# A change to a kernel

A Trainium2 kernel in raw Bass. Each change is traced through the code before it is run; then its result is given, and at the end why.

## The inputs

From the reference program:

~~~python
D_MODEL = 2048
BATCH = 1
SEQ = 256
DEPTH = 1
PLE_DIM = 256
CHUNK = 128
SGU_GROUPS = 8
SGU_GROUP_DIM = 128
SGU_WIDTH = SGU_GROUPS * SGU_GROUP_DIM
SB_HEADS = 8
SB_HEAD_DIM = 128
SB_WIDTH = SB_HEADS * SB_HEAD_DIM
Q_BLOCK = 128
FFN_HIDDEN = ((8 * D_MODEL + 3 * 256 - 1) // (3 * 256)) * 256
EPS = 1e-6
IN_COLS = 2 * SGU_WIDTH + 3 * SB_WIDTH + 2 * D_MODEL
N_MEM = 256
D_MIX = D_MODEL
D_CONV = 3 * D_MIX // 8
D_POOL = 3 * D_MIX // 8
D_XATT = D_MIX // 4
CONV_HEAD_DIM = 128
CONV_HEADS = D_CONV // CONV_HEAD_DIM
CONV_WIDTH = 3
POOL_WINDOWS = (2, 4, 8, 16)
POOL_GROUPS = len(POOL_WINDOWS)
POOL_GROUP_DIM = D_POOL // POOL_GROUPS
XATT_HEADS = 4
XATT_HEAD_DIM = D_XATT // XATT_HEADS
D_FF = ((8 * D_MODEL // 3 + 255) // 256) * 256
FFN_CONV_WIDTH = 3
D_IN = 3 * D_CONV + D_POOL + D_XATT
_drawn_inputs = setup_inputs
def setup_inputs(seed=0):
    out = dict(first_inputs(seed))
    for name, value in second_inputs(seed + 1).items():
        if name != "x":
            out[name + "_2"] = value
    return out
def setup_inputs(seed=0):
    import zlib
    import numpy as np
    out = dict(_drawn_inputs(seed))
    spreads = {}
    factors = {'sgu_norm_g': 4.246,
     'q_norm_g': 6.023,
     'k_norm_g': 6.213,
     'ple_norm_g': 6.022,
     'g_mem_2': 8.0,
     'pool_scale_2': 8.798,
     'ffn_conv_b_2': 26.861,
     'g_ffn_2': 5.13}
    for name, (base, spread) in spreads.items():
        noise = np.random.default_rng([zlib.crc32(name.encode()), seed]).standard_normal(out[name].shape)
        drawn = base * np.exp(spread * noise) if base else spread * noise
        out[name] = __import__('jax').numpy.asarray(drawn.astype(out[name].dtype))
    for name, factor in factors.items():
        out[name] = (out[name] * factor).astype(out[name].dtype)
    return out
~~~

## The kernel

This version passes the check below. Parts that the changes do not touch are left out, as marked.

~~~python
from contextlib import ExitStack
import numpy as np
import concourse.bass as bass
from concourse import mybir
P = 128
T = 256
D = 2048
FF = 5632
KF = FF // P
# ... lines 10 to 16 stand in the diff
ACT = mybir.ActivationFunctionType
F32 = mybir.dt.float32
# ... lines 19 to 25 stand in the diff
COL = {}
for _name, _n in GAINS:
    COL[_name] = sum(n for _, n in GAINS[:len(COL)])
NCONST = sum(n for _, n in GAINS)
POOL_TILES = ((0, 0), (0, 1), (1, 0), (1, 1), (1, 2), (2, 1), (2, 2))
MIX_ORDER = (12, 14, 0, 6, 8, 10, 2, 4)
class Queue:
    def __init__(self, sem):
        self.sem = sem
# ... lines 35 to 37 left out
    def wait(self, tokens):
        for token in tokens:
            if token is None:
                continue
            if isinstance(token, list):
                self.wait(token)
                continue
            sem, value = token
            if self.waited.get(sem.name, 0) < value:
                self.waited[sem.name] = value
                self.ops.append(lambda e, s=sem, v=value: e.wait_ge(s, v))
    def do(self, fn, *tokens):
        self.wait(tokens)
        self.n += 1
        self.ops.append(lambda e: fn(e).then_inc(self.sem, 1))
        return (self.sem, self.n)
    def plain(self, fn, *tokens):
        self.wait(tokens)
        self.ops.append(fn)
# ... lines 57 to 59 left out
class Loads:
    def __init__(self, queue):
        self.queue = queue
        self.count = {}
    def load(self, sem, dst, src, *tokens):
        self.count[sem.name] = self.count.get(sem.name, 0) + 16
        self.queue.plain(lambda e: e.dma_start(dst, src).then_inc(sem, 16), *tokens)
        return (sem, self.count[sem.name])
class Parts:
    def __init__(self, hi, lo, n):
        self.hi = hi
        self.lo = lo
        self.ready = [None] * n
# ... lines 73 to 75 left out
        self.after = after
# ... lines 77 to 79 left out
def two_block_kernel(nc, t, out):
    with ExitStack() as ctx:
        def sem(name):
            return ctx.enter_context(nc.semaphore(name))
# ... lines 84 to 88 left out
        def view(name, shape, offset, dt=F32):
            return nc.alloc_sbuf_tensor_at(name, shape, dt, offset=offset)
        ps = ctx.enter_context(nc.psum_tensor("ps", [P, 8, 512], F32))
# ... lines 92 to 96 left out
        o_b = reserve(90112)
# ... lines 98 to 105 left out
        assert NCONST * 4 <= 2560 and place[0] <= nc.sbuf_usable_end
        raw = view("raw", [P, RAW, G], o_raw)
        wh = view("wh", [P, RING, G], o_wh, FR)
        wl = view("wl", [P, RING, G], o_wl, FR)
        X = view("X", [P, 2, D], o_x)
        cst = view("cst", [P, NCONST + 1], o_c)
        mats_r = view("mats", [P, 3, P], o_m, FR)
        mats = mats_r[:].bitcast(F32)
        stat = view("stat", [P, 64], o_r)
        part = view("part", [P, T], o_r + 2048)
        small = view("small", [P, 64], o_s)
        tmp = view("tmp", [P, 2048], o_t)
        ident = view("ident", [P, P], o_i)
        Y = view("Y", [P, 1024], o_y)
        Z = view("Z", [P, 1024], o_z)
        YQ = Y.rearrange("p (q g c j) -> p q g c j", q=4, g=2, c=4)
        ZT = Z.rearrange("p (a g c j) -> p c g a j", a=4, g=2, c=4)
        ZA = Z.rearrange("p (a e) -> p a e", a=4)
        TA = tmp[:, 0:1024]
        ST = TA.rearrange("p (b c) -> p b c", b=2)
        TB = tmp[:, 1024:2048]
        strict = mats[:, 2, :]
        SUMS = stat[:, 0:8].rearrange("p (b n) -> p b n", b=2)
        HS = stat[:, 8:16]
        HV = stat[:, 16:24]
        HW = stat[:, 24:32]
        HR = stat[:, 32:40]
        RT = small[:, 0:2]
        RTM = small[:, 2:4]
# ... lines 135 to 140 stand in the diff
        SW = small[:, 48:64]
        mx = small[:, 24:26]
        nb = small[:, 26:28]
        sums = small[:, 28:30]
        rinv = small[:, 30:32]
        def parts(name, off_hi, off_lo, n):
            return Parts(view(name + "_hi", [P, n, T], off_hi, FR), view(name + "_lo", [P, n, T], off_lo, FR), n)
        h1 = parts("h1", o_a, o_a + 16384, 16)
        x1g = parts("x1g", o_a, o_a + 16384, 16)
        x2g = parts("x2g", o_a, o_a + 16384, 16)
        x4g = parts("x4g", o_a, o_a + 16384, 16)
        K = 1024
        U = view("U", [P, 8, T], o_b)
        VS = view("VS", [P, 2, 1024], o_b + 8 * K)
        WS = view("WS", [P, 8, P], o_b + 16 * K)
# ... lines 156 to 161 stand in the diff
        mats_in = view("mats_in", [P, 3, P], o_b + 73 * K)
        tri = view("tri", [P, P], o_b + 72 * K)
        SG = view("SG", [P, 8, 2, 512], o_b)
        merged = parts("merged", o_b, o_b + 16 * K, 16)
        ya = parts("ya", o_b + 32 * K, o_b + 40 * K, 8)
        yb = parts("yb", o_b + 48 * K, o_b + 56 * K, 8)
        QN = view("QN", [P, 8, T], o_b + 64 * K)
        KN = view("KN", [P, 8, T], o_b + 72 * K)
        VA = view("VA", [P, 2, 1024], o_b + 80 * K)
        act1 = parts("act1", o_b, o_b + 44 * K, KF)
        act2 = parts("act2", o_b, o_b + 44 * K, KF)
        x3g = parts("x3g", o_b, o_b + 16 * K, 16)
        MR = view("MR", [P, 16, T], o_b + 32 * K)
        mix = parts("mix", o_b + 32 * K, o_b + 48 * K, 16)
        mg = parts("mg", o_b + 48 * K, o_b + 64 * K, 16)
        PR = view("PR", [P, 2, T], o_b + 80 * K)
        pp = parts("pp", o_b + 82 * K, o_b + 84 * K, 2)
        Z1 = view("Z1", [P, 10, T], o_b + 64 * K)
        KX = view("KX", [P, 4, T], o_a + 28 * K)
        VX = view("VX", [P, 2, 512], o_b + 80 * K)
        Z2 = view("Z2", [P, 12, T], o_a)
# ... lines 183 to 193 stand in the diff
        sp = Queue(sem("s_sp"))
        pe = Queue(sem("s_pe"))
        act = Queue(sem("s_act"))
# ... lines 197 to 203 stand in the diff
        granules = []
        todo = {}
        def at(step, fn):
            todo.setdefault(step, []).append(fn)
        def gemm_chunk(src, kind, operand, order, after=None, index=0, bank=None, between=()):
            chunk = Chunk(kind, after)
# ... lines 210 to 216 left out
            for i, k0 in enumerate(order):
                for fn in (f for j, f in between if j == i):
                    fn()
                granules.append((chunk, src[index, i], operand, k0, i == 0, i == len(order) - 1))
# ... lines 221 to 226 left out
        def banks(chunk):
            b = chunk.bank
            return ps[:, b, :], ps[:, b + 1, :]
        def fold(sq, first, *tokens):
            k = dve.do(lambda e: e.tensor_tensor(sq[:, 0:512], sq[:, 0:512], sq[:, 512:1024], ALU.add), *tokens)
            if first:
                return dve.do(lambda e: e.tensor_tensor(part[:], sq[:, 0:T], sq[:, T:2 * T], ALU.add), k,
                              part_tok.get("pe"), part_tok.get("inv"))
            k = dve.do(lambda e: e.tensor_tensor(sq[:, 0:T], sq[:, 0:T], sq[:, T:2 * T], ALU.add), k)
            return dve.do(lambda e: e.tensor_tensor(part[:], part[:], sq[:, 0:T], ALU.add), k)
        def norm_sum(p_tok, norm):
            for b in range(2):
                norm["sum"] = pe.do(lambda e, b=b: e.matmul(ps[:, 6, b:b + 1], part[:, b * P:(b + 1) * P],
                                                            one, start=True, stop=True), p_tok, bank_free[6])
            part_tok["pe"] = norm["sum"]
        def norm_end(step, norm):
            rt = norm["rt"]
            def root():
                v = dve.do(lambda e: e.tensor_scalar(vt, ps[:, 6, 0:2], 1.0 / D, EPS, ALU.mult, ALU.add), norm["sum"])
                bank_free[6] = v
                norm["v"] = act.do(lambda e: e.activation(rt, vt, ACT.Sqrt), v)
            def invert():
                norm["tok"] = inverse(rt, vt, wt, norm["v"])
                part_tok["inv"] = norm["tok"]
            at(step, root)
            at(step + 1, invert)
        def squares(n, tok, norm):
            for b in range(2):
                norm["sq"] = act.do(lambda e, b=b: e.activation(TB[:, 512 * b:512 * b + 512],
                                                                X[:, b, 512 * n:512 * n + 512], ACT.Square,
                                                                accum_out=SUMS[:, b, n:n + 1]),
                                    tok, part_tok.get("tb"))
            part_tok["tb"] = norm["sq"]
        def rows_root(norm):
            k = dve.do(lambda e: e.tensor_reduce(vt, SUMS, AX_X, ALU.add), norm["sq"])
            v = dve.do(lambda e: e.tensor_scalar(vt, vt, 1.0 / D, EPS, ALU.mult, ALU.add), k)
# ... lines 263 to 271 left out
        def spread(step, j, src, src_tok, gname, dest, free, norm, gap=4):
            got = {}
            def first():
                got["hi"] = []
                for c in range(4 * j, 4 * j + 4):
                    got["hi"].append(act.do(lambda e, c=c: e.activation(dest.hi[:, c, :], src[:, c, :], ACT.Copy,
                                                                        scale=gain(gname, c)), src_tok(), free()))
# ... lines 279 to 293 left out
        part_tok = {}
# ... lines 295 to 299 left out
        turned = {"n": 0, "y": [], "z": []}
        def turn(src, *tokens):
            n = turned["n"]
            turned["n"] += 1
            for b in range(2):
                done = dve.do(lambda e, b=b: e.transpose(YQ[:, :, b].rearrange("p q c j -> p c q j"),
                                                         src[:, b, :].rearrange("p (c q j) -> p c q j", c=4, q=4)),
                              *tokens, turned["y"])
            there = moves.load(s_rows[n % 2], rows_out[n % 2], Y[:], done)
            for q in range(4):
                back = moves.load(s_turn[n % 4], ZA[32 * q:32 * q + 32],
                                  rows_out[n % 2, :, 256 * q:256 * q + 256].rearrange("(a i) e -> i a e", a=4),
                                  there, turned["z"])
            turned["y"] = there
            turned["rows"] = done
            return back
        def split_turned(dest, c, tok):
            for h in range(2):
                hi_, lo_ = (tiles(x[:, c:c + 4, :])[:, :, h] for x in (dest.hi, dest.lo))
                hi = act.do(lambda e, o=hi_, h=h: e.copy(o, ZT[:, :, h]), tok)
                lo = dve.do(lambda e, o=lo_, i=hi_, h=h: e.tensor_tensor(o, ZT[:, :, h], i.bitcast(F32), ALU.subtract), hi)
            turned["z"] = lo
            for k in range(c, c + 4):
                dest.ready[k] = lo
        def turn_now(src, tok, bk):
            for c in range(4):
                for b in range(2):
                    at_ = (c % 2) * T + b * P
                    done = pe.do(lambda e, c=c, b=b, at_=at_: e.transpose(
                        ps[:, bk + c // 2, at_:at_ + P], src[:, b, c * P:(c + 1) * P], ident[:]),
                        tok, bank_free[bk], bank_free[bk + 1], got_mats["ident"])
            return done
        def turned_tile(bk, c):
            return ps[:, bk + c // 2, (c % 2) * T:(c % 2 + 1) * T]
        def tiles(x):
            return x.rearrange("p c (g a j) -> p c g a j", g=2, a=4)
        def unfold(s, n, tok, gname, dest, free, norm):
            g = {}
            xs = X[:, :, 512 * n:512 * n + 512]
            soon = n == 3 and norm is not norm4
            def a():
                squares(n, tok, norm)
                if not soon:
                    g["t"] = turn(xs, tok)
            def b():
                if soon:
                    g["t"] = turn_now(xs, tok, 6)
                for i in range(4):
                    c = 4 * n + i
                    src = turned_tile(6, i) if soon else ZT[:, i:i + 1]
                    as_src = (lambda v, c=c: v[:, c, :]) if soon else (lambda v, c=c: tiles(v[:, c:c + 1, :]))
                    hi = act.do(lambda e, c=c, s=src, f=as_src: e.activation(f(dest.hi), s, ACT.Copy, scale=gain(gname, c)),
                                g["t"], free())
                    if soon and i % 2 == 0:
                        first = (c, src, as_src)
                        continue
                    for c, src, as_src in ((first, (c, src, as_src)) if soon else ((c, src, as_src),)):
                        for h in range(1 if soon else 2):
                            half = (lambda v: v) if soon else (lambda v, h=h: v[:, 0, h])
                            dest.ready[c] = dve.do(lambda e, c=c, s=src, f=as_src, h=half: e.scalar_tensor_tensor(
                                h(f(dest.lo)), h(s), gain(gname, c), h(f(dest.hi).bitcast(F32)), ALU.mult, ALU.subtract),
                                hi)
                if soon:
                    bank_free[6] = bank_free[7] = [hi, dest.ready[c]]
                else:
                    turned["z"] = [hi, dest.ready[c]]
# ... lines 366 to 370 left out
        def residual(gname, dest, norm, free, n):
            def after(s, chunk):
                tok = [dve.do(lambda e, b=b: e.tensor_tensor(
                    X[:, b, 512 * n:512 * n + 512], banks(chunk)[b], X[:, b, 512 * n:512 * n + 512], ALU.add),
                    chunk.done, got_mats["x"]) for b in range(2)]
                chunk.drained = list(tok)
                unfold(s, n, tok, gname, dest, free, norm)
            return after
        st_tok = {}
        norm1 = {"rt": RT}
        norm2 = {"rt": RT}
        norm3 = {"rt": RT}
        norm4 = {"rt": RT}
        normm = {"rt": RTM}
# ... lines 385 to 392 stand in the diff
        pe.wait([t_zero, t_one])
        for i in range(WARM):
            pe.plain(lambda e: e.matmul(ps[:, 0, 0:P], warm[:], warm[:], start=True, stop=True))
# ... lines 396 to 407 stand in the diff
            sq = TB if j % 2 == 0 else TA
            g = {}
            def a():
                g["sq"] = act.do(lambda e: e.activation(sq, XT[:, 4 * j:4 * j + 4, :].rearrange("p k t -> p (k t)"),
                                                        ACT.Square), t_x[2 * j + 1], sq_tok.get(j - 2))
            def b():
                sq_tok[j] = part_tok["tb"] = fold(sq, j == 0, g["sq"], sq_tok.get(j - 1))
# ... lines 415 to 419 left out
        def constants():
            act.wait([got_mats["cst"]])
            dve.wait([got_mats["cst"]])
            got_mats["mats"] = act.do(lambda e: e.copy(mats_r[:], mats_in[:]), got_mats["raw"])
            got_mats["gq"] = dve.do(lambda e: e.tensor_scalar(gqs, gain("gq", 0), float(P) ** -0.5, None, ALU.mult))
# ... lines 425 to 428 left out
        def after_vsgu(n):
            def after(s, chunk):
# ... lines 431 to 434 left out
                def z():
                    for b in range(2):
                        tok.append(act.do(lambda e, b=b: e.activation(VS[:, b, sl], banks(chunk)[b],
                                                                      ACT.Gelu_apprx_tanh, scale=RT[:, b:b + 1]),
# ... lines 439 to 443 left out
                def a():
                    g["sq"] = act.do(lambda e: e.activation(TA.rearrange("p (b c) -> p b c", b=2), VS[:, :, sl],
                                                            ACT.Square), tok)
                def b():
                    k = dve.do(lambda e: e.tensor_reduce(ss, TA.rearrange("p (g c) -> p g c", c=P), AX_X, ALU.add),
                               g["sq"])
                    g["s"] = dve.do(lambda e: e.tensor_scalar(sv, ss, 1.0 / P, EPS, ALU.mult, ALU.add), k)
# ... lines 451 to 465 left out
        def after_u(n):
            def after(s, chunk):
                rows = rows1[n]
                g = {}
                def a():
                    g["u"] = [act.do(lambda e, b=b: e.activation(rows[:, b, :], banks(chunk)[b], ACT.Gelu_apprx_tanh,
                                                                 scale=RT[:, b:b + 1]), chunk.done, norm1["tok"])
# ... lines 473 to 494 left out
        bank_free = {4: None, 5: None, 6: None, 7: None}
        def sgu_pair(step, q):
            bk = 6 + q % 2
# ... lines 498 to 505 left out
            def b():
                g["y"] = []
                for i in range(2):
                    gg = 2 * q + i
                    m = TA[:, i * T:(i + 1) * T].rearrange("p (b t) -> p b t", b=2)
                    tok = dve.do(lambda e, i=i, gg=gg, m=m: e.scalar_tensor_tensor(
# ... lines 512 to 519 left out
            def d():
                tok = dve.do(lambda e: e.tensor_tensor(ya.lo[:, 2 * q:2 * q + 2, :], U[:, 2 * q:2 * q + 2, :],
# ... lines 522 to 527 left out
        def after_qk(dst, g_ap, n):
            def after(s, chunk):
                rows = rows1[n]
# ... lines 531 to 536 left out
                    k = dve.do(lambda e: e.tensor_reduce(HS, TB.rearrange("p (g c) -> p g c", c=P), AX_X, ALU.add), g["sq"])
# ... lines 538 to 568 left out
        def after_va(n):
            def after(s, chunk):
                sl = slice(512 * n, 512 * n + 512)
                tok = [act.do(lambda e, b=b: e.activation(VA[:, b, sl], banks(chunk)[b], ACT.Copy,
                                                          scale=RT[:, b:b + 1]), chunk.done) for b in range(2)]
# ... lines 574 to 600 left out
        def head(step, h):
            base = 384 + 768 * (h % 2)
# ... lines 603 to 628 left out
                g["lo"] = dve.do(lambda e: e.tensor_tensor(TL[:], LM, TH[:].bitcast(F32), ALU.subtract), g["hi"])
            def f3():
                pe.wait([g["lo"], bank_free[5]])
# ... lines 632 to 667 left out
        def after_ub(n):
            def after(s, chunk):
                tok = [dve.do(lambda e, b=b: e.tensor_tensor(ST[:, b, :], banks(chunk)[b], SG[:, 4 + n, b, :], ALU.mult),
# ... lines 671 to 702 left out
        def after_ffn1(n):
            def after(s, chunk):
                g = {}
                h0 = T * (n % 2)
                def z():
                    g["s"] = [act.do(lambda e, b=b: e.activation(ST[:, b, h0:h0 + T], banks(chunk)[b][:, 0:T], ACT.Silu,
                                                                 scale=RT[:, b:b + 1]),
# ... lines 710 to 751 left out
        def after_ple(n):
            def after(s, chunk):
                def a():
                    tok = [dve.do(lambda e, b=b: e.tensor_tensor(ST[:, b, :], banks(chunk)[b], ST[:, b, :], ALU.mult),
# ... lines 756 to 759 left out
                    xt = st_tok["free"] = dve.do(lambda e: e.tensor_tensor(xs, xs, ST, ALU.add), tok)
# ... lines 761 to 768 left out
        def after_z(name, uses, scale, norm):
            def after(s, chunk):
# ... lines 771 to 776 left out
                def c():
                    z_tok[name] = []
                    turned["z"] = []
                    for i, (what, j) in enumerate(uses):
                        if what == "u":
                            tok = conv_tok[j] = dve.do(lambda e, i=i, j=j: e.tensor_tensor(
                                tiles(CU[:, j:j + 1, :]), ZT[:, 2 * i:2 * i + 1], ZT[:, 2 * i + 1:2 * i + 2], ALU.mult),
                                g["t"])
                        elif what == "cb":
                            for h in range(2):
                                tok = dve.do(lambda e, i=i, j=j, h=h: e.tensor_tensor(
# ... lines 788 to 814 left out
        def after_vx(s, chunk):
            kv_tok["v"] = [act.do(lambda e, b=b: e.activation(VX[:, b, :], banks(chunk)[b], ACT.Copy,
                                                              scale=RTM[:, b:b + 1]), chunk.done, normm["tok"])
# ... lines 818 to 883 left out
        def pool_tile(step, i):
# ... lines 885 to 887 left out
            def a():
                k0 = dve.do(lambda e: e.tensor_tensor(W1[:, 1:], v[:, 1:], v[:, 0:T - 1], ALU.add),
# ... lines 890 to 893 left out
            def widen(which):
                for f in which:
                    src, dst, sh = g["at"]
# ... lines 897 to 901 left out
            def a3():
                src = g["at"][0]
                inv16 = cst[:, COL["inv16"] + 16 * i:COL["inv16"] + 16 * i + 16]
                k2 = dve.do(lambda e: e.tensor_tensor(scr, src[:, 0:16], inv16, ALU.mult), g["k"])
                k3 = dve.do(lambda e: e.scalar_tensor_tensor(v[:, 16:], src[:, 16:], gain("inv", i), v[:, 16:],
                                                             ALU.mult, ALU.subtract), g["k"])
                g["v"] = [k3, dve.do(lambda e: e.tensor_tensor(v[:, 0:16], scr, v[:, 0:16], ALU.subtract), k2)]
                pt_tok[i] = g["v"]
            def b():
                g["hi"] = act.do(lambda e: e.copy(pool.hi[:, i, :], v), g["v"], kv_last.done)
            def c():
                pool.ready[i] = dve.do(lambda e: e.tensor_tensor(pool.lo[:, i, :], v, pool.hi[:, i, :].bitcast(F32),
                                                                 ALU.subtract), g["hi"])
# ... lines 915 to 921 left out
        def conv_taps(step, j):
            g = {}
            def a():
                g["o"] = act.do(lambda e: e.activation(CW[:, j, :], CU[:, j, :], ACT.Copy, scale=gain("conv", 12 + j)),
                                conv_tok[j])
            def b():
                o = dve.do(lambda e: e.scalar_tensor_tensor(CW[:, j, 1:], CU[:, j, 0:T - 1], gain("conv", 6 + j),
                                                            CW[:, j, 1:], ALU.mult, ALU.add), g["o"])
                conv_tok[j] = dve.do(lambda e: e.scalar_tensor_tensor(CW[:, j, 2:], CU[:, j, 0:T - 2], gain("conv", j),
                                                                      CW[:, j, 2:], ALU.mult, ALU.add), o)
            at(step, a)
            at(step + 1, b)
        def conv_split(step, j):
            g = {}
            def a():
                g["hi"] = act.do(lambda e: e.copy(mix.hi[:, j:j + 2, :], CU[:, j:j + 2, :]), conv_tok[j])
            def b():
                mix.ready[j] = mix.ready[j + 1] = dve.do(lambda e: e.tensor_tensor(
                    mix.lo[:, j:j + 2, :], CU[:, j:j + 2, :], mix.hi[:, j:j + 2, :].bitcast(F32), ALU.subtract), g["hi"])
# ... lines 941 to 943 left out
        for n in range(4):
            ch = gemm_chunk(t["w_in2"], "N", x3g, pairs16, after_z(3 + n, z_uses[n], RT, norm4), 3 + n)
            for i, (what, j) in enumerate(z_uses[n]):
# ... lines 947 to 951 left out
        def after_pool(q):
            def after(s, chunk):
                bk = banks(chunk)
                for c in range(3):
                    src = bk[c // 2][:, (c % 2) * T:(c % 2 + 1) * T]
                    m = 6 + 3 * q + c
                    hi = dve.do(lambda e, src=src, m=m, c=c: e.tensor_scalar(mix.hi[:, m, :], src,
                                                                             gain("pscale", 3 * q + c), None,
                                                                             ALU.mult), chunk.done)
                    mix.ready[m] = dve.do(lambda e, src=src, m=m, c=c: e.scalar_tensor_tensor(
                        mix.lo[:, m, :], src, gain("pscale", 3 * q + c), mix.hi[:, m, :].bitcast(F32),
                        ALU.mult, ALU.subtract), hi)
                chunk.drained = [mix.ready[6 + 3 * q + 2]]
                bank_free[chunk.bank] = bank_free[chunk.bank + 1] = chunk.drained
            return after
        def pool_product(q):
            gemm_chunk(t["pool_w"], "P", pool, (3 * q,), after_pool(q), q, 4)
        pool_product(0)
        for n in range(4):
            gemm_chunk(t["w_out"], "N", mix, MIX_ORDER, residual("ffn2", x4g, norm5, lambda: None, n), n,
# ... lines 972 to 991 stand in the diff
                    for c in range(4):
                        o = dve.do(lambda e, c=c: e.scalar_tensor_tensor(
# ... lines 994 to 1004 stand in the diff
                    g["m"] = dve.do(lambda e: e.tensor_tensor(TB[:, 0:512], TB[:, 0:512], TB[:, 512:1024], ALU.mult),
                                    g["s"])
                def f():
                    g["hi"] = act.do(lambda e: e.copy(hi, TB[:, 0:512]), g["m"])
                def h():
                    tk = dve.do(lambda e: e.tensor_tensor(lo, TB[:, 0:512], hi.bitcast(F32), ALU.subtract), g["hi"])
# ... lines 1011 to 1019 stand in the diff
        fin = {}
        def load_gf():
            fin["gf"] = loads.load(s_gf, GF[:], t["gfin"].partition_broadcast(P), last_up.done)
# ... lines 1023 to 1028 stand in the diff
                tok = [dve.do(lambda e, b=b: e.tensor_tensor(X[:, b, sl], banks(chunk)[b], X[:, b, sl], ALU.add),
                              chunk.done) for b in range(2)]
                chunk.drained = list(tok)
                def a():
                    squares(n, tok, norm6)
                def b():
                    fin[n] = dve.do(lambda e: e.tensor_tensor(
                        X[:, :, sl], X[:, :, sl], GF[:, sl].unsqueeze(1).broadcast_to([P, 2, 512]), ALU.mult),
# ... lines 1037 to 1072 stand in the diff
            if i < HALVED:
                in_tok[i] = [loads.load((s_half, s_slot)[a][slot], raw[:, slot, 512 * a:512 * a + 512],
                                        granules[i][1][:, 512 * a:512 * a + 512]) for a in range(2)]
                return
            in_tok[i] = loads.load(s_slot[slot], raw[:, slot, :], granules[i][1], lo_tok[i - RAW] if i >= RAW else None)
        def multiply(i, order=((0, 0), (0, 1), (1, 0), (1, 1))):
            chunk, _, operand, k0, first, last = granules[i]
            r = i % RING
            bk = banks(chunk)
            need = [lo_tok[i]]
            if first and chunk.before is not None:
                assert chunk.before.drained
                need.append(chunk.before.drained)
            if chunk.bank >= 4:
                need += [x for x in (bank_free[chunk.bank], bank_free[chunk.bank + 1]) if x is not None]
            if chunk.kind == "P":
                tiles = [(k0 + a, c, wi) for wi, (a, c) in enumerate(POOL_TILES)]
# ... lines 1090 to 1096 stand in the diff
            assert all(x is not None for x in need)
            pe.wait(need)
            mms = []
            if chunk.kind == "N":
                for a, b in order:
                    k = k0 + a
                    w_hi = wh[:, r, 512 * a:512 * a + 512]
                    w_lo = wl[:, r, 512 * a:512 * a + 512]
                    x_hi = operand.hi[:, k, b * P:(b + 1) * P]
                    x_lo = operand.lo[:, k, b * P:(b + 1) * P]
                    start = first and a == 0
# ... lines 1108 to 1113 stand in the diff
                    dst = bk[c // 2][:, (c % 2) * T:(c % 2 + 1) * T]
                    w_hi = wh[:, r, P * wi:P * wi + P]
                    w_lo = wl[:, r, P * wi:P * wi + P]
                    start = first and c // 2 not in opened
                    opened.add(c // 2)
                    stop = last and all(c2 != c for _, c2, _ in tiles[n + 1:])
# ... lines 1120 to 1127 stand in the diff
            dst, lhs, rhs, start, stop = mms[-1]
            pe_tok[i] = pe.do(lambda e: e.matmul(dst, lhs, rhs, start=start, stop=stop, skip_group_check=True))
            chunk.done = pe_tok[i]
# ... lines 1131 to 1137 stand in the diff
                load_x(i)
            fetch(i)
        for i in range(RAW, 6):
            load_x(i)
        beside = {6: lambda: load_x(6), 7: lambda: load_x(7), 8: load_constants, 16: load_sgu}
        for q in range(4):
            beside[100 + 10 * q] = lambda q=q: load_rows(q)
        steps = max(max(todo) + 1, total + RING)
        s = 0
        while s < steps or todo:
# ... lines 1148 to 1156 stand in the diff
                free = pe_tok[s - RING] if s >= RING else None
                r, slot = s % RING, s % RAW
                hi = act.do(lambda e, r=r, slot=slot: e.copy(wh[:, r, :], raw[:, slot, :]), in_tok[s], free)
                lo_tok[s] = dve.do(lambda e, r=r, slot=slot: e.tensor_tensor(
                    wl[:, r, :], raw[:, slot, :], wh[:, r, :].bitcast(F32), ALU.subtract), hi)
            if s < total:
# ... lines 1163 to 1166 left out
            while s in todo:
                for fn in todo.pop(s):
                    fn()
# ... lines 1170 to 1181 left out
        def _(e):
            sp.run(e)
# ... lines 1184 to 1195 left out
def tiles_of(x):
    return np.ascontiguousarray(x.T.reshape(-1, P, x.shape[0]).transpose(1, 0, 2))
def stream(w, order=None):
# ... lines 1199 to 1202 left out
    return np.ascontiguousarray(v).reshape(n // 512, k // 256, P, 1024)
def paired(w):
    k, n = w.shape
    return np.ascontiguousarray(w.reshape(k, 2, n // 512, 256).transpose(0, 2, 1, 3)).reshape(k, n)
def columns(v):
    return v.reshape(-1, P).T
def kernel(**inputs):
# ... lines 1210 to 1212 left out
    i = {k: np.asarray(v) for k, v in inputs.items()}
    w_in = i["w_in"][0]
    cols = lambda a, b: w_in[:, a:b]
    w_in = np.concatenate([cols(1024, 2048), cols(0, 1024), cols(3072, 4096), cols(2048, 3072), cols(4096, 5120),
                           cols(5120, 9216)], axis=1)
    w2 = i["w_in_2"][0]
    tile = lambda base, j: w2[:, base + P * j:base + P * (j + 1)]
    cb, cc, cx = (lambda j: tile(0, j)), (lambda j: tile(768, j)), (lambda j: tile(1536, j))
    w2 = np.concatenate([w2[:, 3072:3584], w2[:, 2304:3072]] + [f(j) for j in range(6) for f in (cc, cx)] +
                        [cb(j) for j in range(6)], axis=1)
    pw = i["pool_w_2"][0]
    pool = np.zeros((2, 1, P, 1024), np.float32)
    for q in range(2):
        for wi, (a, c) in enumerate(POOL_TILES):
            for g in range(2):
                r0, r1 = max(P * a, 192 * g), min(P * a + P, 192 * g + 192)
                c0, c1 = max(P * c, 192 * g), min(P * c + P, 192 * g + 192)
                if r0 < r1 and c0 < c1:
                    pool[q, 0, r0 - P * a:r1 - P * a, P * wi + c0 - P * c:P * wi + c1 - P * c] = \
                        pw[2 * q + g, r0 - 192 * g:r1 - 192 * g, c0 - 192 * g:c1 - 192 * g]
# ... lines 1233 to 1239 stand in the diff
        (1.0 / window).astype(np.float32).T, (window >= 4).astype(np.float32).T, (window >= 8).astype(np.float32).T,
        (window >= 16).astype(np.float32).T,
        (1.0 / count).astype(np.float32).transpose(1, 0, 2).reshape(P, 96)], axis=1)
# ... lines 1243 to 1248 stand in the diff
        "tri": (r <= c).astype(np.float32), "ident": (r == c).astype(np.float32),
        "ws": np.ascontiguousarray(i["w_s"][0].transpose(2, 0, 1)), "bs": np.ascontiguousarray(i["b_s"][0]),
        "w_in": stream(w_in), "w_up_a": stream(i["w_up_a"][0]), "w_up_b": stream(i["w_up_b"][0]),
        "w_o": stream(i["w_o"][0]), "w_ffn_in": stream(paired(i["w_ffn_in"][0])), "w_ffn_out": stream(i["w_ffn_out"][0]),
        "w_ple_gate": stream(i["w_ple_gate"][0]), "w_ple": stream(i["w_ple"][0]), "w_in2": stream(w2),
        "w_kv": stream(i["w_kv_2"][0]), "pool_w": pool,
# ... lines 1255 to 1260 left out
    out = nc.dram_tensor("out_0", (P, 2, D), _mybir.dt.float32, kind="ExternalOutput").ap()
# ... lines 1262 to 1264 left out
    return np.ascontiguousarray(y.transpose(1, 0, 2)).reshape(1, T, D)
~~~

## The check

Each version is built for the chip and then run in the instruction-level simulator with its race detector on. The run must end, and the outputs must be finite and agree with the reference within bounds. A version can fail by a data race, a semaphore race, a deadlock, NaN or inf, wrong values, a read of memory that it has not written, or a refusal by the build. The simulator fills memory that was never written with NaN and refuses most reads of bytes that still belong to an earlier tile.

## Change 1, to the kernel above

~~~diff
--- before.py
+++ after.py
@@ -10,7 +10,7 @@
 EPS = 1e-6
 RAW = 4
 RING = 4
-WARM = 12
+WARM = 8
 HALVED = 3
 G = 1024
 ALU = mybir.AluOpType
@@ -19,7 +19,7 @@
 FR = mybir.dt.float32r
 AX_X = mybir.AxisListType.X
 GAINS = (
-    ("attn", 16), ("gq", 1), ("gk", 1), ("sgu", 8), ("ffn", 16), ("ple", 16), ("mix", 16), ("mem", 16),
+    ("gq", 1), ("gk", 1), ("sgu", 8), ("ffn", 16), ("ple", 16), ("mix", 16), ("mem", 16),
     ("ffn2", 16), ("conv", 18), ("pscale", 6), ("fconv", 264), ("fbias", 88),
     ("inv", 6), ("m4", 6), ("m8", 6), ("m16", 6), ("inv16", 96),
 )
@@ -135,6 +135,7 @@
         SS = small[:, 4:20]
         gqs = cst[:, NCONST:NCONST + 1]
         one = stat[:, 40:41]
+        BASE = stat[:, 42:44]
         vt = small[:, 20:22]
         wt = small[:, 22:24]
         SV = small[:, 32:48]
@@ -156,6 +157,7 @@
         BS = view("BS", [P, 8, P], o_b + 20 * K)
         rows1 = [view(f"rows1{i}", [P, 2, 512], o_b + (24 + 4 * i) * K) for i in range(2)]
         XT = view("XT", [P, 16, T], o_b + 32 * K)
+        X0 = view("X0", [P, 16 + T], o_b + 32 * K - 64)
         TH = view("TH", [P, 384], o_r + 1024, FR)
         TL = view("TL", [P, 384], o_t, FR)
         warm = view("warm", [P, P], o_b + 60 * K)
@@ -183,11 +185,12 @@
         pool = parts("pool", o_a + 16384, o_a + 16384 + 6 * K, 6)
         rows2 = view("rows2", [P, 2, 512], o_b + 84 * K)
         GF = view("GF", [P, D], o_a)
+        FW = view("FW", [P, 4, T], o_b + 40 * K)
         s_slot = [sem(f"s_slot{i}") for i in range(RAW)]
         s_half = [sem(f"s_half{i}") for i in range(HALVED)]
         s_in = [sem(f"s_in{i}") for i in range(8)]
-        s_attn, s_cst, s_mats, s_misc, s_late, s_mem, s_out, s_ident, s_x, s_gf = (sem(n) for n in (
-            "s_attn", "s_cst", "s_mats", "s_misc", "s_late", "s_mem", "s_out", "s_ident", "s_x", "s_gf"))
+        s_attn, s_cst, s_mats, s_misc, s_late, s_mem, s_out, s_out2, s_ident, s_x, s_gf = (sem(n) for n in (
+            "s_attn", "s_cst", "s_mats", "s_misc", "s_late", "s_mem", "s_out", "s_out2", "s_ident", "s_x", "s_gf"))
         s_turn = [sem(f"s_turn{i}") for i in range(4)]
         s_rows = [sem(f"s_rows{i}") for i in range(2)]
         rows_out = nc.dram_tensor("rows", (2, P, 1024), F32, kind="Internal").ap()
@@ -197,7 +200,7 @@
         dve = Queue(sem("s_dve"))
         gp = Queue(sem("s_gp"))
         loads = Loads(sp)
-        early = Loads(act)
+        beside_act = Loads(act)
         moves = Loads(gp)
         def gain(name, i):
             return cst[:, COL[name] + i:COL[name] + i + 1]
@@ -385,8 +388,8 @@
         norm5 = {"rt": RT}
         norm6 = {"rt": RT}
         LSET = "natural_log_exp_and_others"
-        t_attn = early.load(s_attn, cst[:, 0:16], t["cst"][:, 0:16])
-        t_x = [early.load(s_in[0], XT[:, 0:2, :], t["xt"][:, 0:2, :])]
+        t_first = beside_act.load(s_attn, X0[:], t["x0"])
+        t_x = [beside_act.load(s_in[0], XT[:, 1, :], t["xt"][:, 1, :])]
         act.plain(lambda e: e.preload_act_table_set("gelu_apprx_tanh_and_others"))
         t_zero = dve.do(lambda e: e.memset(warm[:], 0.0))
         t_one = dve.do(lambda e: e.memset(one, 1.0))
@@ -396,12 +399,14 @@
         def load_x(j):
             t_x.append(loads.load(s_in[j], XT[:, 2 * j:2 * j + 2, :], t["xt"][:, 2 * j:2 * j + 2, :]))
         got_mats = {}
-        act.wait([t_attn])
-        dve.wait([t_attn])
+        act.wait([t_first])
+        dve.wait([t_first])
         def first_x(c):
-            hi = act.do(lambda e: e.activation(h1.hi[:, c, :], XT[:, c, :], ACT.Copy, scale=gain("attn", c)), t_x[c // 2])
+            src, scale = X0[:, 16:] if c == 0 else XT[:, c, :], X0[:, c:c + 1]
+            hi = act.do(lambda e: e.activation(h1.hi[:, c, :], src, ACT.Copy, scale=scale), t_x[c // 2] if c else None)
             h1.ready[c] = dve.do(lambda e: e.scalar_tensor_tensor(
-                h1.lo[:, c, :], XT[:, c, :], gain("attn", c), h1.hi[:, c, :].bitcast(F32), ALU.mult, ALU.subtract), hi)
+                h1.lo[:, c, :], src, scale, h1.hi[:, c, :].bitcast(F32), ALU.mult, ALU.subtract), hi)
+            return hi
         for c in range(2 * HALVED, 16):
             at(c // 2, lambda c=c: first_x(c))
         def first_sum(j):
@@ -972,20 +977,23 @@
                        between=((2, lambda: pool_product(1)),) if n == 0 else ())
         def after_ffn2(n):
             def after(s, chunk):
-                bk = 4 + 2 * (n % 2)
-                F = ps[:, bk:bk + 2, :].rearrange("p b (k t) -> p (b k) t", k=2)
+                F = FW if n < 21 else TA.rearrange("p (k t) -> p k t", k=4)
                 C = TB.rearrange("p (k t) -> p k t", k=4)
                 g = {}
                 def z():
                     g["st"] = stage_rows(chunk, ST, RT, norm5["tok"], st_tok.get("free"))
                 def y():
-                    g["t"] = st_tok["free"] = turn_now(ST, g["st"], bk)
+                    g["t"] = turn(ST, g["st"])
+                    st_tok["free"] = turned["rows"]
+                def w():
+                    turned["z"] = g["f"] = [act.do(lambda e, h=h: e.copy(tiles(F)[:, :, h], ZT[:, :, h]), g["t"],
+                                                   part_tok.get("f"), st_tok["free"]) for h in range(2)]
                 hi = act2.hi[:, 2 * n:2 * n + 2, :].rearrange("p k t -> p (k t)")
                 lo = act2.lo[:, 2 * n:2 * n + 2, :].rearrange("p k t -> p (k t)")
                 def a():
                     g["c"] = [act.do(lambda e, c=c: e.activation(C[:, c, :], F[:, c, :], ACT.Identity,
                                                                  scale=gain("fconv", 176 + 4 * n + c),
-                                                                 bias=gain("fbias", 4 * n + c)), g["t"], part_tok["tb"])
+                                                                 bias=gain("fbias", 4 * n + c)), g["f"], part_tok["tb"])
                               for c in range(4)]
                 def b():
                     g["o"] = []
@@ -994,11 +1002,12 @@
                             C[:, c, 1:], F[:, c, 0:T - 1], gain("fconv", 88 + 4 * n + c), C[:, c, 1:],
                             ALU.mult, ALU.add), g["c"][c])
                         g["o"].append(o)
+                def b2():
                     for c in range(4):
                         g["o"][c] = dve.do(lambda e, c=c: e.scalar_tensor_tensor(
                             C[:, c, 2:], F[:, c, 0:T - 2], gain("fconv", 4 * n + c), C[:, c, 2:],
                             ALU.mult, ALU.add), g["o"][c])
-                    bank_free[bk] = bank_free[bk + 1] = [g["c"], g["o"]]
+                    part_tok["f"] = [g["c"], g["o"]]
                 def c_():
                     g["s"] = act.do(lambda e: e.activation(TB[:, 0:512], TB[:, 0:512], ACT.Silu), g["o"])
                 def d():
@@ -1011,9 +1020,9 @@
                     act2.ready[2 * n] = act2.ready[2 * n + 1] = tk
                     part_tok["tb"] = tk
                 z()
-                at(s + 2, y)
-                for i, fn in enumerate((a, b, c_, d, f, h)):
-                    at(s + 2 + i, fn)
+                at(s + 1, y)
+                for i, fn in enumerate((w, a, b, b2, c_, d, f, h)):
+                    at(s + 9 + i - (i > 5), fn)
             return after
         for n in range(22):
             last_up = gemm_chunk(t["w_up2"], "N", x4g, pairs16, after_ffn2(n), n)
@@ -1023,6 +1032,8 @@
         at(len(granules) + RING, load_gf)
         def store(b, c0, c1, tok):
             fin["out"] = loads.load(s_out, out[:, b, c0:c1], X[:, b, c0:c1], tok)
+        def store_beside(b, c0, c1, tok):
+            fin["out2"] = beside_act.load(s_out2, out[:, b, c0:c1], X[:, b, c0:c1], tok)
         def after_down(n):
             def after(s, chunk):
                 sl = slice(512 * n, 512 * n + 512)
@@ -1037,36 +1048,41 @@
                         norm6["sq"], fin["gf"])
                 at(s + 1, a)
                 at(s + 2, b)
+                def base():
+                    k = dve.do(lambda e: e.tensor_reduce(BASE, SUMS[:, :, 0:3], AX_X, ALU.add), norm6["sq"])
+                    fin["base"] = dve.do(lambda e: e.tensor_scalar(BASE, BASE, 1.0 / D, EPS, ALU.mult, ALU.add), k)
                 if n == 2:
+                    at(s + 3, base)
                     at(s + 3, lambda: act.plain(lambda e: e.preload_act_table_set("sqrt_and_others")))
             def last(s, chunk):
                 sl = slice(1536, 2048)
                 for b in range(2):
                     finish_rows(b, sl, dve.do(lambda e, b=b: e.tensor_tensor(
                         X[:, b, sl], banks(chunk)[b], X[:, b, sl], ALU.add), (chunk.half, chunk.done)[b]))
-                sp.wait([fin["out"]])
+                sp.wait([fin["out"], fin["out2"]])
             return after if n < 3 else last
         def finish_rows(b, sl, tok):
             v, w, r = vt[:, b:b + 1], wt[:, b:b + 1], RT[:, b:b + 1]
             sq = act.do(lambda e: e.activation(TB[:, 512 * b:512 * b + 512], X[:, b, sl], ACT.Square,
                                                accum_out=SUMS[:, b, 3:4]), tok)
-            k = dve.do(lambda e: e.tensor_reduce(v, SUMS[:, b, :], AX_X, ALU.add), sq)
-            k = dve.do(lambda e: e.tensor_scalar(v, v, 1.0 / D, EPS, ALU.mult, ALU.add), k)
+            k = dve.do(lambda e: e.scalar_tensor_tensor(v, SUMS[:, b, 3:4], 1.0 / D, BASE[:, b:b + 1], ALU.mult, ALU.add),
+                       sq, fin["base"])
             done = inverse(r, v, w, act.do(lambda e: e.activation(r, v, ACT.Sqrt), k))
-            def by_act(c0, c1):
-                store(b, c0, c1, act.do(lambda e: e.activation(X[:, b, c0:c1], X[:, b, c0:c1], ACT.Copy, scale=r),
+            def by_act(where, c0, c1):
+                where(b, c0, c1, act.do(lambda e: e.activation(X[:, b, c0:c1], X[:, b, c0:c1], ACT.Copy, scale=r),
                                         done, fin[2]))
             store(b, 1024, 1536, dve.do(lambda e: e.tensor_scalar(X[:, b, 1024:1536], X[:, b, 1024:1536], r, None,
                                                                   ALU.mult), done, fin[2]))
-            by_act(0, 512)
+            by_act(store, 0, 512)
             store(b, 1536, 2048, dve.do(lambda e: e.scalar_tensor_tensor(X[:, b, sl], X[:, b, sl], r, GF[:, sl],
                                                                          ALU.mult, ALU.mult), done))
-            by_act(512, 1024)
+            by_act(store_beside, 512, 1024)
         for n in range(4):
             gemm_chunk(t["w_down"], "N", act2, pairs44, after_down(n), n)
         total = len(granules)
         lo_tok = [None] * total
         pe_tok = [None] * total
+        first_tok = {}
         in_tok = [None] * total
         def fetch(i):
             slot = i % RAW
@@ -1090,7 +1106,11 @@
             else:
                 tiles = [(k0 + a, c, 4 * a + c) for a in range(2) for c in range(4)]
             if i < HALVED:
-                halves = [(lo_tok[i][a], operand.ready[k0 + a]) for a in range(2)]
+                stages = {}
+                for a in range(2):
+                    stages[6 * a] = first_tok[i, a]
+                    stages[6 * a + 2] = [operand.ready[k0 + a]]
+                    stages[6 * a + 4] = [lo_tok[i][a]]
                 need = []
             else:
                 need += [operand.ready[k] for k in sorted({k for k, _, _ in tiles})]
@@ -1108,6 +1128,8 @@
                     stop = last and a == 1
                     mms += [(bk[b], x_hi, w_hi, start, False), (bk[b], x_hi, w_lo, False, False),
                             (bk[b], x_lo, w_hi, False, stop)]
+                if i < HALVED:
+                    mms = [mms[6 * a + 3 * b + part] for a in range(2) for part in (0, 2, 1) for b in range(2)]
             else:
                 opened = set()
                 for n, (k, c, wi) in enumerate(tiles):
@@ -1120,8 +1142,8 @@
                     mms += [(dst, w_hi, operand.hi[:, k, :], start, False), (dst, w_hi, operand.lo[:, k, :], False, False),
                             (dst, w_lo, operand.hi[:, k, :], False, stop)]
             for n, (dst, lhs, rhs, start, stop) in enumerate(mms[:-1]):
-                if i < HALVED and n % 6 == 0:
-                    pe.wait(halves[n // 6])
+                if i < HALVED:
+                    pe.wait(stages.get(n, []))
                 def one(e, a=(dst, lhs, rhs), s=start, p=stop):
                     return e.matmul(*a, start=s, stop=p, skip_group_check=True)
                 pe.plain(one)
@@ -1131,7 +1153,7 @@
         def load_rows(q):
             got_mats["x"] = loads.load(s_x, X[:, :, 512 * q:512 * q + 512], t["x"][:, :, 512 * q:512 * q + 512])
         def load_constants():
-            got_mats["cst"] = loads.load(s_cst, cst[:, 16:NCONST], t["cst"][:, 16:NCONST])
+            got_mats["cst"] = loads.load(s_cst, cst[:, 0:NCONST], t["cst"])
             got_mats["raw"] = loads.load(s_mats, mats_in[:], t["mats"])
         for i in range(RAW):
             if i > 0:
@@ -1148,9 +1170,10 @@
             if s < HALVED:
                 lo_tok[s] = []
                 for a in range(2):
-                    first_x(2 * s + a)
+                    x_hi = first_x(2 * s + a)
                     c = slice(512 * a, 512 * a + 512)
                     hi = act.do(lambda e, s=s, c=c: e.copy(wh[:, s, c], raw[:, s, c]), in_tok[s][a])
+                    first_tok[s, a] = [x_hi, hi]
                     lo_tok[s].append(dve.do(lambda e, s=s, c=c: e.tensor_tensor(
                         wl[:, s, c], raw[:, s, c], wh[:, s, c].bitcast(F32), ALU.subtract), hi))
             elif s < total:
@@ -1233,7 +1256,7 @@
     window = np.repeat(np.array([2, 4, 8, 16]), 192).reshape(6, P)
     count = np.minimum(np.arange(16)[None, None, :] + 1.0, window[:, :, None])
     cst = np.concatenate([
-        columns(i["attn_norm_g"]), columns(i["q_norm_g"]), columns(i["k_norm_g"]), columns(i["sgu_norm_g"]),
+        columns(i["q_norm_g"]), columns(i["k_norm_g"]), columns(i["sgu_norm_g"]),
         columns(i["ffn_norm_g"]), columns(i["ple_norm_g"]), columns(i["g_mix_2"]), columns(i["g_mem_2"]),
         columns(i["g_ffn_2"]), columns(i["conv_w_2"]), columns(i["pool_scale_2"]),
         columns(paired(i["ffn_conv_w_2"][0])), columns(paired(i["ffn_conv_b_2"])),
@@ -1243,6 +1266,7 @@
     r, c = np.arange(P)[:, None], np.arange(P)[None, :]
     arrays = {
         "x": np.ascontiguousarray(i["x"][0].reshape(2, P, D).transpose(1, 0, 2)), "gfin": i["g_final_2"],
+        "x0": np.concatenate([columns(i["attn_norm_g"]), tiles_of(i["x"][0])[:, 0]], axis=1),
         "xt": tiles_of(i["x"][0]), "p": tiles_of(i["p"][0, 0]), "mem": tiles_of(i["mem_2"][0]),
         "cst": np.ascontiguousarray(cst),
         "mats": np.ascontiguousarray(np.stack([np.ones((P, P)), r > c, r < c], axis=1).astype(np.float32)),
~~~

### Trace

1. The diff, in order.
- WARM 12 to 8: warm matmuls into bank 0.
- "attn" leaves GAINS, so the `cst` columns shift.
- BASE = stat[:, 42:44].
- X0 [P, 272] at o_b+32K-64; FW [P, 4, 256] at o_b+40K.
- Semaphore s_out2; `early` renamed `beside_act`.
- First loads: X0, then XT tile 1. `first_x` reads X0 and returns `hi`.
- `after_ffn2`: `turn` through Y, DRAM rows and Z replaces `turn_now` through banks 4-7. The stages move, and `part_tok["f"]` is new.
- Tail: `store_beside`, `base`, a fused sum in `finish_rows`.
- `multiply` for i < 3: staged waits and reordered matmuls.
- `load_constants` and the host arrays.

2. Constants. The old NCONST is 16+1+1+8+64+16+18+6+264+88+24+96 = 602; the new one is 586. The host concatenation drops the same 16 leading columns. `loads.load(s_cst, cst[:, 0:NCONST], t["cst"])` writes 586 columns from 586, and `constants` waits `got_mats["cst"]` on ACT and DVE. No printed line still calls gain("attn", ...).

3. X0 contents. The host array "x0" is [128,16] beside [128,256], so 272 columns. X0 is 1088 bytes: 64 below 32K, then 1024, exactly XT tile 0. `act.wait([t_first])` and `dve.wait([t_first])` precede every use. first_x(0) passes None, which `wait` skips. first_x(1) waits t_x[0], whose load now covers tile 1 alone. Does `first_sum(0)` read tile 0 unordered? It runs on ACT after the t_first wait, and t_x[0] was waited in step 0 by first_x(1). It closes.

4. The 64 bytes below 32K belong to rows1[1] (28K to 32K). Can a writer reach them before gain 15 is read? The last reader is first_x(15) at step 7. rows1[1] is written by ACT in `after_u(1)` after its `chunk.done`; those matmuls need h1.ready[15], the DVE token of the last gain read. Ordered.

5. First granules. For i < 3, mms becomes, per a, indices 6a+3b+part with parts 0, 2, 1. For a=0: positions 0,1 are hi*hi, needing x_hi and w_hi (stage 0, `first_tok`); 2,3 are x_lo*w_hi, needing operand.ready (stage 2); 4,5 are x_hi*w_lo, needing lo_tok (stage 4). For a=1 the stages are 6, 8, 10. The loop covers positions 0 to 10; the last matmul, position 11, follows the wait at 10. The start flag is on part 0 of each b, in separate banks, and comes first. None of these granules is the last of eight, so no stop flag is misplaced. The definition of pairs16 is left out; the pairing of k0 with 2s is the one `first_x(2 * s + a)` relies on.

6. ffn2 schedule. Chunk n ends at s, chunk n+1 at s+8. Stages: z at s, y s+1, w s+9, a 10, b 11, b2 12, c_ 13, d 14, f 14 (9+6-1), h 15. Turn n+1 is also emitted at s+9. Does its load into Z miss the readers of turn n? w(n) was put in that step's list at s, y(n+1) at s+8, so w(n) runs first and sets `turned["z"]`; the four loads of turn n+1 then wait both ACT copies. The wait holds.

7. Y and DRAM rows. The next transposes wait `turned["y"]`, the completed store. The four loads share s_turn[n%4], and `back` carries the full total, 64 more per use, so w waits for all four quarters. The row buffer returns after two turns; by then gp has waited turned["z"] of w(n), which had waited the loads of n. The same chain precedes any reuse of s_turn four turns later. The skill's DMA page orders dependent DMAs only by a full completion count, and `there` supplies it for store then load.

8. ST. z(n+1) at s+8 waits `st_tok["free"]`, the DVE transposes of y(n). For n=21, F is TA, the same bytes as ST; w waits st_tok["free"], now the transposes of n=21, and no z follows. The body of stage_rows is left out, but it receives this token.

9. FW, 40K to 44K. Earlier owner: mix.hi (32K to 48K). The first w follows chunk.done of the first w_up2 chunk, after the w_out matmuls on PE; TensorE matmuls complete in program order by the skill's TensorE page. Later owner: act2.hi tiles 40 to 43. n=20 writes tiles 40,41 in f, waiting g["m"], which follows g["s"] and g["o"], hence every DVE read of FW; the ACT reads come through g["c"]. n=21 uses TA and writes 42,43. Between chunks w(n+1) at s+17 waits `part_tok["f"]` from s+12. Shapes: tiles(FW)[:, :, h] and ZT[:, :, h] are both [P,4,4,32], g and a in the same places. Values match.

10. TB. a(n+1) at s+18 waits part_tok["tb"] set by h at s+15. n=21 finishes at s+15, while its pair of the 22 down granules would be due at s+21 in ascending order; pairs44 is left out. n=20 is ready at s+7. First down squares come at s+23. Removing the bank_free update removes only the accesses it guarded.

11. Tail. `base` at s+3 waits norm6["sq"] of chunk 2, and in-order ACT covers chunks 0 and 1 through the same count. It reads columns 0 to 2 of SUMS, while finish_rows writes column 3. v = sum3/D + (sum012/D + EPS), the same quantity. DVE waits sq and fin["base"], as the skill's VectorE page requires even on one engine. BASE misses `one` (column 40) and HR (32 to 39).

12. Stores. store_beside issues on ACT after waiting the token of its own scale. s_out2 reaches 32 over b = 0,1; `sp.wait([fin["out"], fin["out2"]])` waits for 32, and 96 on s_out. Nothing is left in flight.

13. Warm matmuls use bank 0 on PE ahead of the real ones; fewer alter no data.

14. Weighing. No fault was found. The riskiest new access is the reload of Z for turn n+1 in the step where w(n) reads it; `turned["z"] = g["f"] = ...`, emitted first in that step, closes it. FW over act2.hi closes through g["m"] and the TA choice at n=21. The remainder rests on the unprinted order of pairs44 and on stage_rows. The forecast is a pass.

Verdict before the run: it passes the check (chance of passing: 87 in 100).

### Result

The version read memory that it had not written, or went out of bounds.

~~~text
RuntimeError: Attempt to read data for sbuf tensor XT_76 (id: 33) accessed memory that's potentially conflicting with
  - X0_77 (line 90, 
~~~

## Trying a fix

The message, cut after "line 90, ", names `XT_76` (id 33) as the tensor being read and `X0_77` as the one whose bytes conflict. Change 1 makes `X0` a second allocation: 1088 bytes from 64 below 32K, so its last 1024 bytes are tile 0 of `XT`. Only `X0[:]` is loaded there; the `XT` loads start at tile 1. `first_x(0)` reads through `X0`, but `first_sum(0)` squares `XT[:, 0:4, :]`, whose tile 0 belongs to `X0`. Step 3 asked about order, which is not the fault. The new `X0` line set it off. A repair can give both views one allocation; that keeps the single load of gains and tile 0, and covers every other read through `XT`. `FW` is written and read under its own name.

~~~diff
--- before.py
+++ after.py
@@ -157,6 +157,6 @@
         BS = view("BS", [P, 8, P], o_b + 20 * K)
         rows1 = [view(f"rows1{i}", [P, 2, 512], o_b + (24 + 4 * i) * K) for i in range(2)]
-        XT = view("XT", [P, 16, T], o_b + 32 * K)
-        X0 = view("X0", [P, 16 + T], o_b + 32 * K - 64)
+        X0 = view("X0", [P, 16 + 16 * T], o_b + 32 * K - 64)
+        XT = X0[:, 16:16 + 16 * T].rearrange("p (k t) -> p k t", k=16)
         TH = view("TH", [P, 384], o_r + 1024, FR)
         TL = view("TL", [P, 384], o_t, FR)
@@ -389,5 +389,5 @@
         norm6 = {"rt": RT}
         LSET = "natural_log_exp_and_others"
-        t_first = beside_act.load(s_attn, X0[:], t["x0"])
+        t_first = beside_act.load(s_attn, X0[:, 0:16 + T], t["x0"])
         t_x = [beside_act.load(s_in[0], XT[:, 1, :], t["xt"][:, 1, :])]
         act.plain(lambda e: e.preload_act_table_set("gelu_apprx_tanh_and_others"))
@@ -403,5 +403,5 @@
         dve.wait([t_first])
         def first_x(c):
-            src, scale = X0[:, 16:] if c == 0 else XT[:, c, :], X0[:, c:c + 1]
+            src, scale = XT[:, c, :], X0[:, c:c + 1]
             hi = act.do(lambda e: e.activation(h1.hi[:, c, :], src, ACT.Copy, scale=scale), t_x[c // 2] if c else None)
             h1.ready[c] = dve.do(lambda e: e.scalar_tensor_tensor(
~~~

Gains and all sixteen tiles now share one allocation ending at 48K as before, so `first_sum(0)` reads bytes written under the same tensor. The load still moves 272 columns, and tile k still starts at 32K plus 1024k. Risks are a left-out use of `XT` that an access pattern does not support, and a later fault in the new `FW` path or tail that the early stop hid. The trace's orderings there hold on the printed code, so a pass is likely. Chance of passing: 84 in 100.

The patched version passed the check.

The pass confirms that the check refused a read through `XT` of bytes loaded under `X0`, and that nothing further in the change fails it. The cut message does not name the reading instruction; `first_sum(0)` is the only printed read of tile 0 through `XT`. One allocation was not the only repair: squaring tile 0 through `X0` and tiles 1 to 3 through `XT` would also read each byte under the name that loaded it, if no left-out line reads tile 0 through `XT`. The patch only quiets the check: loads, waits and addresses stay as they were, and the first load still moves 272 columns. It gives up no overlap and no part of the change. The patched version was not run on a chip, and the printed code shows no second place to mend.

## Why change 1 failed

The deciding rule is the stated check: most reads of bytes that still belong to an earlier tile are refused, even when the read is ordered after the write. Before the change the gains went to `cst`, and all of XT was loaded and read under one name.

On a chip (not run) the bytes hold the right values, and `act.wait([t_first])` waits the full 16 before the squares, which the Trainium skill's DMA page accepts as landed. Only the checker objects.

The trace in hindsight. Step 3 went wrong. It noted that X0 covers "exactly XT tile 0", asked "Does `first_sum(0)` read tile 0 unordered?", and closed on the wait for t_first. Order and correct bytes were tested; the name under which they were written was not. The assumption was that two `view` calls over the same bytes are interchangeable within one lifetime.

The printed code allowed the question before the run: `view` calls `nc.alloc_sbuf_tensor_at` once for each name, and the check's text refuses most reads of bytes that belong to an earlier tile.

Step 4 looked at the 64 bytes shared with rows1[1] and ordered them soundly, but asked no ownership question about the 1024 bytes beside them. Step 14 therefore ranked the Z reload as the riskiest access and missed this read. The patched version leaves the ordering that steps 3 and 4 found untouched.

To carry over. When a change writes part of a buffer through an overlapping `alloc_sbuf_tensor_at` view, list each later read of those bytes under another name that has not rewritten them since: correct order and values do not satisfy a checker that tracks which allocation owns the bytes.
